# A change to a kernel

A Trainium2 kernel in raw Bass. Each change is traced through the code before it is run; then its result is given, and at the end why.

## The inputs

From the reference program:

~~~python
D_MODEL = 1024
BATCH = 1
SEQ = 512
DEPTH = 1
NSA_HEADS = 8
NSA_KV_GROUPS = 2
NSA_HPG = NSA_HEADS // NSA_KV_GROUPS
NSA_HEAD_DIM = 64
CMP_BLOCK = 32
CMP_STRIDE = 16
CMP_HIDDEN = 256
SLC_BLOCK = 64
SLC_COUNT = 16
WINDOW = 512
Q_BLOCK = 128
ROPE_THETA = 500000.0
ROPE_DIM = NSA_HEAD_DIM // 4
RET_HEADS = 4
RET_HEAD_DIM = 128
RET_CHUNK = 128
RET_ROT_BASE = 10000.0
MLP_HIDDEN = 4 * D_MODEL
NORM_EPS = 1e-6
NEG = -1e30
BIG = 1e30
NSA_Q_W = NSA_HEADS * NSA_HEAD_DIM
NSA_KV_W = NSA_KV_GROUPS * NSA_HEAD_DIM
RET_W = RET_HEADS * RET_HEAD_DIM
IN_SIZES = (NSA_Q_W, NSA_KV_W, NSA_KV_W, NSA_KV_W, NSA_KV_W, NSA_KV_W, NSA_KV_W, 3 * NSA_HEADS,
            RET_W, RET_W, RET_W, RET_W, D_MODEL, D_MODEL)
IN_WIDTH = sum(IN_SIZES)
DEPTH_2 = 2
N_A_LAYERS = DEPTH_2 // 2
N_B_LAYERS = DEPTH_2 - N_A_LAYERS
MLSTM_HEADS = 8
MLSTM_QK_DIM = D_MODEL // 2 // MLSTM_HEADS
MLSTM_V_DIM = D_MODEL // MLSTM_HEADS
MLSTM_CHUNK = 64
MLSTM_IN = sum(MLSTM_SPLITS)
D_FF = 2816
def setup_inputs(seed=0):
    out = dict(first_inputs(seed))
    for name, value in second_inputs(seed + 1).items():
        if name != "x":
            out[name + "_2"] = value
    return out
def setup_inputs(seed=0):
    import zlib
    import numpy as np
    out = dict(_drawn_inputs(seed))
    spreads = {}
    factors = {'cmp_pos_k': 8.0}
    for name, (base, spread) in spreads.items():
        noise = np.random.default_rng([zlib.crc32(name.encode()), seed]).standard_normal(out[name].shape)
        drawn = base * np.exp(spread * noise) if base else spread * noise
        out[name] = __import__('jax').numpy.asarray(drawn.astype(out[name].dtype))
    for name, factor in factors.items():
        out[name] = (out[name] * factor).astype(out[name].dtype)
    return out
~~~

## The kernel

This version passes the check below. Parts that the changes do not touch are left out, as marked.

~~~python
from contextlib import ExitStack
import numpy as np
import concourse.bass as bass
from concourse import mybir
F32, F32R = mybir.dt.float32, mybir.dt.float32r
BF16, I32 = mybir.dt.bfloat16, mybir.dt.int32
ACT = mybir.ActivationFunctionType
ALU = mybir.AluOpType
AX_X = mybir.AxisListType.X
P = 128
S = 512
D = 1024
KT = D // P
TT = S // P
# ... lines 15 to 17 left out
NEG = -1e30
# ... lines 19 to 26 left out
MH, MK, MV = 8, 64, 128
FH, FD = 16, 64
# ... lines 29 to 40 left out
        self.sem = sem
        self.n = 0
def shape_constants():
# ... lines 44 to 67 left out
    at, off = {}, 0
    for k, v in c.items():
        at[k] = (off, off + v.shape[1])
# ... lines 71 to 88 left out
    f.update(mqk=(4, [(KT, 256)]), mg=(1, [(KT, 128)]), mv=(4, [(4, 512)]), mo=(4, [(4, 512)]), mout=(4, [(4, 512)]))
# ... lines 90 to 97 left out
def packed_weights(inputs):
# ... lines 99 to 108 left out
    def rows(name, a, start, groups):
# ... lines 110 to 148 left out
def build(nc, io, at):
    top = ExitStack()
    with top:
        def sb(ctx, name, shape, dt=F32):
            return ctx.enter_context(nc.sbuf_tensor(name, shape, dt))
        def tally(name):
            return Tally(top.enter_context(nc.semaphore(name)))
# ... lines 156 to 159 left out
        with ExitStack() as same:
            a_plain = sb(same, "a_plain", [P, KT, S])
        a_hi = sb(top, "a_hi", [P, KT, S], F32R)
        a_lo = sb(top, "a_lo", [P, KT, S], F32R)
# ... lines 164 to 166 left out
        ident_b = sb(top, "ident_b", [P, P], BF16)
        bias_b = sb(top, "bias_b", [P, P], BF16)
        work4 = sb(top, "work4", [P, 4, S])
        sq, y_part = ([work4[:, 2 * n + r, :] for r in range(2)] for n in range(2))
        with ExitStack() as same:
            gain_row = sb(same, "gain_row", [P, D])
        total = sb(top, "total", [P, S])
# ... lines 174 to 178 left out
        post_col = sb(top, "post_col", [P, TT])
        part_col = sb(top, "part_col", [P, TT])
        conv = sb(top, "conv", [P, 4, 88])
        sizes = (KT * S, KT * S, KT * S, TT * MH * (MV + 1))
        with ExitStack() as same:
            big = [sb(same, f"big{i}", [P, n]) for i, n in enumerate(sizes)]
# ... lines 185 to 191 stand in the diff
            fx_first = sb(same, "fx_first", [P, 4, S], F32R)
        with ExitStack() as same:
            sb(same, "shared_front", [P, 4096])
            pos_i = sb(same, "pos_i", [P, S], I32)
        shared = sb(top, "shared", [P, SHARED])
        neg_max, row_sum = ([sb(top, f"{n}{r}", [P, 4]) for r in range(3)] for n in ("neg_max", "row_sum"))
# ... lines 198 to 200 left out
        def big_tiles(i, first=0, tiles=KT, dt=F32):
            src = big[i] if dt == F32 else big_halves[i]
            return src[:, first * S:(first + tiles) * S].rearrange("p (k s) -> p k s", s=S)
        bank = [top.enter_context(nc.psum_tensor(f"bank{i}", [P, 512], F32)) for i in range(8)]
        def cst(name):
            return const[:, at[name][0]:at[name][1]]
        ident = cst("ident")
# ... lines 208 to 211 left out
        products_done, evacuated = tally("products_done"), tally("evacuated")
        rows_done, rows_out = tally("rows_done"), tally("rows_out")
        part_ready, part_used = tally("part_ready"), tally("part_used")
        gelu_ready, tapped = tally("gelu_ready"), tally("tapped")
        hid_ready, first_out = tally("hid_ready"), tally("first_out")
# ... lines 217 to 219 left out
        sums_ready, root_ready, inv_ready, spread_ready = (tally(n) for n in ("sums_ready", "root_ready", "inv_ready", "spread_ready"))
        halves_done, half_out = tally("halves_done"), tally("half_out")
        gains_in, weights_in = tally("gains_in"), tally("weights_in")
        positions_in, high_staged, den_ready = (tally(n) for n in ("positions_in", "high_staged", "den_ready"))
        scaled, updated, split_hi_done, split_lo_done = (tally(n) for n in ("scaled", "updated", "split_hi_done", "split_lo_done"))
        turned, turned_out, turned_hi = tally("turned"), tally("turned_out"), tally("turned_hi")
        keys_staged = tally("keys_staged")
        staged, scores_ready, max_ready, probs_ready = (tally(n) for n in ("staged", "scores_ready", "max_ready", "probs_ready"))
        probs_turned, probs_copied, out_ready, out_done = (tally(n) for n in ("probs_turned", "probs_copied", "out_ready", "out_done"))
        bias_row_in = [tally(f"bias_row_in{r}") for r in range(2)]
        bias_row_used = tally("bias_row_used")
        logits_ready = tally("logits_ready")
# ... lines 232 to 237 stand in the diff
        gain_row_in, y_taken, y_squared, y_gained, post_rooted = (tally(n) for n in ("gain_row_in", "y_taken", "y_squared", "y_gained", "post_rooted"))
        x_updated, pre_rooted, x_normed, rows_turned, plain_kept = (tally(n) for n in ("x_updated", "pre_rooted", "x_normed", "rows_turned", "plain_kept"))
        x_turned, x_copied = tally("x_turned"), tally("x_copied")
        stored = tally("stored")
        LEAD = 32
        led = [products_done, evacuated, rows_done, rows_out, part_ready, part_used, hi_ready, lo_ready, scores_ready,
               max_ready, probs_ready, probs_turned, probs_copied, out_ready, out_done, staged, keys_staged, bias_row_used,
               logits_ready, gap_ready, decay_ready, head_gated, weighted, gelu_ready, tapped, hid_ready,
# ... lines 246 to 248 left out
        third_w = [a_lo[:, 4 * n:4 * n + 4, :].rearrange("p k s -> p (k s)") for n in range(2)]
# ... lines 250 to 282 left out
        def hi_part(act, spec, nxt, b, q, m, half=None):
# ... lines 284 to 303 left out
            act.activation(dst[0][:, cols], raw[slot][:, cols], ACT.Copy).then_inc(hi_half_ready.sem if half == 0 else hi_ready.sem, 1)
        def lo_part(dve, spec, nxt, b, q, m, half=None):
# ... lines 306 to 316 left out
            if (nxt if beyond else spec).stacked:
                w, src = (x[:, 0:n].rearrange("p (k c) -> p k c", c=P)[:, :, P // 2:P] for x in (dst[0], raw[slot]))
                dve.tensor_tensor(w, src, w.bitcast(F32), ALU.subtract).then_inc(lo_ready.sem, 1)
# ... lines 320 to 329 left out
        def finish(spec):
# ... lines 331 to 336 left out
        def none(eng, b, slot, m):
# ... lines 338 to 402 left out
        def dense(name, chunks, early_dve=none, late_dve=none, early_act=none, late_act=none, tile_ready=None,
# ... lines 404 to 541 left out
        def dense_rows(name, evac_dve=None, evac_act=None, late_dve=none, late_act=none, between=None, xs=None, tile_ready=None):
# ... lines 543 to 546 left out
            def rows(fn):
# ... lines 548 to 553 left out
                            eng.wait_ge(rows_done.sem, m["rows"] + g * (TT - 1) + t + 1)
# ... lines 555 to 592 left out
        a_tiles = [(a_hi[:, k, :], a_lo[:, k, :]) for k in range(KT)]
        def two_chunks(xs):
            return [[[(k * 256 + c * P, x) for k, x in enumerate(xs)] for c in range(2)]]
# ... lines 596 to 660 left out
        def add_and_split(vec, also=None):
# ... lines 662 to 700 left out
            def count():
# ... lines 702 to 719 left out
        def rows_post(name, y, post, xs, ready, low_bank, add, pre, ahead_act=next_weights, ahead_dve=next_weights,
# ... lines 721 to 839 left out
            def high_pair(act, pair):
                for i, k in enumerate(order):
# ... lines 842 to 845 left out
                    act.activation(a_hi[:, k, 2 * P * pair:2 * P * (pair + 1)], turn_banks[k // 2][:, cols], ACT.Copy,
                                   scale=pre(k)).then_inc(split_hi_done.sem, 1)
# ... lines 848 to 1001 left out
        def first_tiles():
# ... lines 1003 to 1007 left out
            b_pool = pool_step.n
            def sync(sp):
                sp.dma_start(gains[:, :], io["gains"]).then_inc(gains_in.sem, 16)
                n = SLOT // 2
                def tile(k):
                    sp.dma_start(xT[:, k, :], io["x_tiles"][:, k, :]).then_inc(x_in[k].sem, 16)
# ... lines 1014 to 1021 left out
                sp.dma_start(const[:, :], io["const"]).then_inc(inputs_in[1].sem, 16)
                sp.dma_start(conv[:, :, :], io["conv"]).then_inc(inputs_in[3].sem, 16)
            def gpsimd(pool):
                pool.memset(ident_b[:, :], 0.0).then_inc(warm_ready.sem, 1)
                for t in led:
                    pool.sem_inc(t.sem, LEAD)
                pool.memset(mean_of[:, :], 1.0 / D).then_inc(pool_step.sem, 1)
                pool.memset(warm[:, :], 1.0).then_inc(pool_step.sem, 1)
                pool.memset(one[:, :], 1.0).then_inc(pool_step.sem, 1)
            def ahead_act(act, second_block):
                act.dma_start(xT[:, 0, :], io["x_tiles"][:, 0, :]).then_inc(x_in[0].sem, 16)
                act.wait_ge(pool_step.sem, b_pool + 3)
# ... lines 1034 to 1038 left out
                def square(k):
# ... lines 1040 to 1042 left out
                    act.activation(sq[k % 2][:, :], xT[:, k, :], ACT.Square).then_inc(squared.sem, 1)
                def high_half(b, half):
                    act.wait_ge(((first_half_in, raw_loaded[0]), (second_half_in, raw_loaded[1]))[b][half].sem, 16)
                    cols = columns_of(SLOT, half)
                    act.activation(w_hi[b][:, cols], raw[b][:, cols], ACT.Copy).then_inc((hi_half_ready, hi_ready)[half].sem, 1)
# ... lines 1048 to 1065 left out
            def ahead_dve(dve, second_block):
# ... lines 1067 to 1071 left out
                def low_half(b, half):
                    dve.wait_ge((hi_half_ready, hi_ready)[half].sem, (0, LEAD)[half] + b + 1)
                    cols = columns_of(SLOT, half)
                    dve.tensor_tensor(w_lo[b][:, cols], raw[b][:, cols], w_hi[b][:, cols].bitcast(F32),
                                      ALU.subtract).then_inc((lo_half_ready, lo_ready)[half].sem, 1)
# ... lines 1077 to 1088 left out
                low_half(1, 0)
                low_half(1, 1)
                for k in range(3, KT):
                    total_of(k)
                second_block(None, 2)
                dve.wait_ge(inputs_in[1].sem, 16)
# ... lines 1095 to 1100 stand in the diff
                pe.wait_ge(warm_ready.sem, 1)
                for n in range(WARM):
                    pe.matmul(bank[7][:, 0:P], ident_b[:, :], ident_b[:, :], start=True, stop=True)
            def end_of_first(pe):
                pe.wait_ge(pool_step.sem, b_pool + 3)
                total_mean(b_sum, KT)(pe)
# ... lines 1107 to 1119 left out
        def scaled_to(dst, scale=1.0):
            def early(dve, b, slot, m):
# ... lines 1122 to 1128 left out
                ins.then_inc(evacuated.sem, 1)
            return early
        def copy_to(dst):
            def early(dve, b, slot, m):
# ... lines 1133 to 1135 left out
                ins.then_inc(evacuated.sem, 1)
            return early
        def add_to(dst):
            def early(dve, b, slot, m):
# ... lines 1140 to 1143 left out
                ins.then_inc(evacuated.sem, 1)
            return early
        def scaled_by(dst, scale):
            def early(dve, b, slot, m):
                dve.wait_ge(products_done.sem, m["prod"] + b + 1)
                for c in range(2):
                    ins = dve.tensor_scalar(dst[:, bass.ds(b * 2 + c, 1), :], bank[2 * slot + c][:, None, :], scale, None, ALU.mult)
                ins.then_inc(evacuated.sem, 1)
            return early
        def positions_load(pos_i):
            def sync(sp):
                sp.dma_start(pos_i[:, :], io["positions"][0:1, :].broadcast_to([P, S])).then_inc(positions_in.sem, 16)
            return {"sync": sync}
        def rope_tables(work, pos_i, freq, cos, sin):
            ang, turns, rest = work
            a0 = at["angles"][0]
            b_a, b_d = tables_act.n, tables_dve.n
            def dve_part(dve):
                dve.wait_ge(positions_in.sem, 16)
                if b_a:
                    dve.wait_ge(tables_act.sem, b_a)
# ... lines 1165 to 1177 left out
                dve.wait_ge(tables_dve.sem, b_d + 1)
# ... lines 1179 to 1181 left out
            def act_part(act):
                act.wait_ge(tables_dve.sem, b_d + 1)
                act.activation(sin[:, :], rest[:, :], ACT.Sin).then_inc(tables_act.sem, 1)
                act.wait_ge(tables_dve.sem, b_d + 2)
                act.activation(cos[:, :], turns[:, :], ACT.Sin).then_inc(tables_act.sem, 1)
                act.wait_ge(tables_act.sem, b_a + 1)
                act.activation(sin[:, :], sin[:, :], ACT.Copy, scale=const[:, a0 + freq + 1:a0 + freq + 2]).then_inc(tables_act.sem, 1)
            tables_act.n += 3
            tables_dve.n += 2
            return dve_part, act_part
        def rotate(dve, x, swapped_x, cos, sin):
            like = list(x.shape)
            dve.tensor_tensor(x, x, cos[:, None, :].broadcast_to(like), ALU.mult)
# ... lines 1195 to 1201 stand in the diff
            probs_t = [lent[0:2], lent[2:4]]
            def turned_keys(p, e, j):
                return probs_t[p][e][:, j, j * P:S] if j < 3 else probs_t[p][e][:, 1, 0:P]
            score_bank, turn_bank, out_bank = bank[0:4], bank[4:6], (bank[7], bank[6])
            b_st, b_s, b_m, b_p, b_hi = staged.n, scores_ready.n, max_ready.n, probs_ready.n, high_staged.n
            b_n, b_t, b_c, b_o, b_d = weighted.n, probs_turned.n, probs_copied.n, out_ready.n, out_done.n
            b_e, b_ro, b_cd = free
            heads = [slice(64 * e, 64 * e + 64) for e in range(2)]
            held = [space(n) for n in range(pairs)]
            once = 2 if static else 0
            each = 1 if static else 2
# ... lines 1213 to 1217 left out
            def members(u):
                return [(i, (i + 1) * P, at) for i, at in GROUPS[u % G]]
            def parts_until(u):
                return 2 * (TT * (u // G) + sum(len(x) for x in GROUPS[:u % G]))
            def prob(u, e):
                return probs[2 * (u % 3) + e]
            def column(x, u, r, e):
                return x[u % 3][:, 2 * r + e:2 * r + e + 1]
# ... lines 1226 to 1228 left out
            def last_of(u):
                return u is not None and u % G == G - 1
            def tensor(pe):
                def score(u):
                    n = u // G
                    q, k = held[n]
                    out = [score_bank[2 * (u % 2) + e] for e in range(2)]
                    if u < 2:
                        pe.wait_ge(evacuated.sem, b_e - 1 + u)
# ... lines 1238 to 1255 stand in the diff
                        pe.wait_ge(rows_out.sem, b_ro)
                        pe.wait_ge(cmp_dve.sem, b_cd)
                    pe.wait_ge(weighted.sem, b_n + parts_until(u + 1))
                    for e in range(2):
                        if u >= 1:
                            pe.wait_ge(probs_copied.sem, b_c + 2 * u + e - 1)
                        for i, w, at in members(u):
                            for j in range(at, at + w, P):
                                last = pe.transpose(turn_bank[e][:, j:j + P], prob(u, e)[:, j:j + P], ident)
                        last.then_inc(probs_turned.sem, 1)
                def values(u):
                    n, p = u // G, u // G % 2
                    pe.wait_ge(probs_copied.sem, b_c + 2 * u + 2)
                    if n >= 2:
                        pe.wait_ge(out_done.sem, b_d + (n // 2 if together else n - 1))
                    out = out_bank[0 if together else p]
                    vals = v_of(n)
                    for j in range(TT):
                        for e in range(2):
                            rows = slice(64 * e, 64 * e + 64)
# ... lines 1276 to 1287 left out
            def stage_low(dve, n):
                for r, (st, src) in enumerate(stagings(n)):
                    dve.wait_ge(high_staged.sem, b_hi + once + n * each + r + 1)
                    dve.tensor_tensor(st[1], src, st[0].bitcast(F32), ALU.subtract).then_inc(staged.sem, 1)
            def begin_dve(dve):
                if static:
                    for p in range(2):
                        k = held[p][1]
                        dve.wait_ge(high_staged.sem, b_hi + p + 1)
                        dve.tensor_tensor(k[1], k_of(p), k[0].bitcast(F32), ALU.subtract).then_inc(staged.sem, 1)
# ... lines 1298 to 1310 stand in the diff
                    dve.wait_ge(probs_ready.sem, b_p + parts_until(u + 1))
                    dve.reciprocal(row_sum[u % 3][:, 0:count], row_sum[u % 3][:, 0:count])
                    dve.drain()
                    for r, (i, w, at) in enumerate(members(u)):
                        for e in range(2):
                            x, scale = prob(u, e)[:, at:at + w], column(row_sum, u, r, e)
                            if factor is None:
                                ins = dve.tensor_scalar(x, x, scale, None, ALU.mult)
                            else:
                                ins = dve.tensor_scalar(x, x, scale, factor(n, e, i), ALU.mult, ALU.mult)
                            ins.then_inc(weighted.sem, 1)
                def take(u):
# ... lines 1323 to 1328 left out
                    finish(dve, n, out_bank[0 if together else p]).then_inc(out_done.sem, 1)
# ... lines 1330 to 1339 left out
            def stage_high(act, n):
                if n == 1:
                    act.wait_ge(evacuated.sem, b_e)
                elif n >= 2:
                    act.wait_ge(scores_ready.sem, b_s + G * (n - 1))
                for st, src in stagings(n):
                    act.activation(st[0], src, ACT.Copy).then_inc(high_staged.sem, 1)
            def begin_act(act):
                if static:
                    for p in range(2):
                        act.activation(held[p][1][0], k_of(p), ACT.Copy).then_inc(high_staged.sem, 1)
                stage_high(act, 0)
# ... lines 1352 to 1363 stand in the diff
                    if n >= 2:
                        act.wait_ge(out_ready.sem, b_o + n - 1)
                    for e in range(2):
                        act.wait_ge(probs_turned.sem, b_t + 2 * u + e + 1)
                        for i, w, at in members(u):
                            if i == 3:
                                act.activation(turned_keys(p, e, 3), turn_bank[e][:, 3 * P:4 * P], ACT.Copy)
                            m = min(i + 1, 3)
                            last = act.activation(probs_t[p][e][:, 0:m, i * P:(i + 1) * P],
                                                  turn_bank[e][:, at:at + m * P].rearrange("p (j t) -> p j t", t=P), ACT.Copy)
# ... lines 1374 to 1398 left out
        def first_projections(o, vg, gate, tables, first_attention):
# ... lines 1400 to 1411 left out
            b_pool = pool_step.n
            def clear(pool):
                pool.memset(work4[:, 2:4, :], 0.0).then_inc(pool_step.sem, 1)
                pool.memset(o[:, 0:3, :], 0.0).then_inc(pool_step.sem, 1)
                pool.memset(v_blk[:, :, :, :], 0.0).then_inc(pool_step.sem, 1)
# ... lines 1417 to 1422 left out
            def swaps(pool):
                pool.wait_ge(pool_step.sem, b_pool + 3)
                pool.wait_ge(evacuated.sem, e_q + 2)
                partners(pool, 1, q_swapped[:, :, :], qk[:, 0:4, :])
                pool.wait_ge(tables_act.sem, 3)
                pool.memset(blk[:, :, :, :, NC:CB], 0.0).then_inc(pool_step.sem, 1)
                pool.wait_ge(evacuated.sem, e_q + 4)
                partners(pool, 2, k_swapped[:, 1:3, :], qk[:, 6:8, :])
            def first_swap(act, b, slot, m):
                if b == 0:
                    act.wait_ge(pool_step.sem, b_pool + 3)
                    act.wait_ge(evacuated.sem, e_q + 3)
# ... lines 1435 to 1452 left out
            def halves_swapped(pe):
                pe.wait_ge(evacuated.sem, e_q + 3)
                pe.wait_ge(rotated.sem, b_rot + 1)
                pe.matmul(bank[0][:, :], cst("swap_ret"), qk[:, 4, :], start=True, stop=True)
                pe.matmul(bank[1][:, :], cst("swap_ret"), qk[:, 5, :], start=True, stop=True).then_inc(cmp_pe.sem, 1)
            def hidden(pe):
                pe.wait_ge(evacuated.sem, e_q + 4)
                pe.wait_ge(pool_step.sem, b_pool + 4)
                lag = 6
                for n in range(CB // 2 + lag):
                    for s, j in ((0, n), (1, n - lag)):
                        if j == 0:
                            pe.wait_ge(inputs_in[1 + s].sem, b_in[1 + s] + 16)
                            pe.wait_ge(cmp_dve.sem, d0 + s + 1)
# ... lines 1467 to 1532 left out
            def softmax(dve):
# ... lines 1534 to 1543 left out
                for g in range(KV):
# ... lines 1545 to 1553 left out
                    dve.tensor_tensor(sc[:, g, :, :, :], sc[:, g, :, :, :], coef[:, g, :, :, None].broadcast_to([P, TT, 4, CB]),
                                      ALU.mult).then_inc(cmp_dve.sem, 1)
            def probs_copied_dve(dve):
                for g in range(KV):
                    dve.wait_ge(cmp_pe.sem, p0 + 9 + g)
                    dve.tensor_copy(probs_t[:, g, :], bank[5 + g][:, :]).then_inc(cmp_dve.sem, 1)
            def outputs_copied(dve):
# ... lines 1561 to 1563 left out
                last.then_inc(cmp_dve.sem, 1)
# ... lines 1565 to 1567 left out
            def hidden_copies(act):
                act.wait_ge(cmp_pe.sem, p0 + 4)
                turned_hid = bank[5][:, 0:2 * P].rearrange("p (t s g c) -> p t s g c", t=2, s=2, c=CB)
                act.activation(hid_k[:, :, :, :], turned_hid[:, :, 0, :, :], ACT.Copy).then_inc(cmp_act.sem, 1)
# ... lines 1572 to 1574 left out
            def exponentials(act):
                for g in range(KV):
                    act.wait_ge(cmp_dve.sem, d0 + 5 + g)
                    act.activation(sc[:, g, :, :, :], sc[:, g, :, :, :], ACT.Exp).then_inc(cmp_act.sem, 1)
            def small_loads(sp):
                for s, n in enumerate(("cmp_pos_k", "cmp_pos_v")):
                    sp.dma_start(pe_rows[:, s, :], io[n][0].rearrange("(j l) d -> j (l d)", l=2)).then_inc(inputs_in[0].sem, 16)
                for s, n in enumerate(("cmp_k_w2", "cmp_v_w2")):
                    sp.dma_start(w2[:, s, :, :], io[n][0].rearrange("(t p) d -> p t d", p=P)).then_inc(second_in.sem, 16)
            def large_loads(sp):
                for s, n in enumerate(("cmp_k_w1", "cmp_v_w1")):
                    sp.dma_start(w1[s][:, :, :], io[n][0].rearrange("(j p) n -> p j n", p=P)).then_inc(inputs_in[1 + s].sem, 16)
# ... lines 1587 to 1618 left out
            attention_stage, begin_exp, begin_dve = first_attention((evacuated.n + 4, b_rows, cmp_dve.n))
            def ahead_act(act, second_block):
                second_block()
                hidden_copies(act)
                act.wait_ge(rows_out.sem, b_rows)
# ... lines 1624 to 1647 left out
        def nsa(o, vg, gate, free):
            qk = big_tiles(0)
            space = [big_tiles(1, 4 * r, 4, F32R) for r in range(2)]
            def factor(n, e, i):
                col = 3 * (n // 2) + 12 * e + n % 2 + 1
                return gate[:, i, col:col + 1]
            def finish(dve, n, out):
                dst = o[:, n // 2, :]
                return dve.tensor_tensor(dst, out[:, :], dst, ALU.add)
# ... lines 1657 to 1663 stand in the diff
            cat_hi, cat_lo = big_tiles(0, dt=F32R), big_tiles(1, dt=F32R)
            swapped_q, swapped_k = big_tiles(0, 4, 4), big_tiles(1, 4, 4)
            h = [qk[:, n, :].rearrange("p (t d) -> p t d", d=RD) for n in range(RH)]
            wts, decay = [region(2048 * e, TT, S) for e in range(2)], [region(4096 + S * e, S) for e in range(2)]
            b_att, b_done = out_ready.n, out_done.n
            b_rot = rotated.n
            b_hi, b_lo = split_hi_done.n, split_lo_done.n
            b_w0, b_table = weighted.n, tables_act.n
            def transfers(pool):
# ... lines 1673 to 1676 left out
                for n in range(RH):
                    if n >= 2:
                        pool.wait_ge(weighted.sem, b_w0 + TT * (n - 1))
                    pool.dma_start(decay[n % 2], io["decay"][:, n, :]).then_inc(decays_in[n % 2].sem, 16)
            def split_act(act):
                act.wait_ge(out_done.sem, b_done)
                for k in range(4):
                    act.activation(cat_hi[:, k, :], o[:, k, :], ACT.Copy).then_inc(split_hi_done.sem, 1)
            def split_dve(dve):
                for k in range(4):
                    dve.wait_ge(split_hi_done.sem, b_hi + k + 1)
                    dve.tensor_tensor(cat_lo[:, k, :], o[:, k, :], cat_hi[:, k, :].bitcast(F32), ALU.subtract).then_inc(split_lo_done.sem, 1)
# ... lines 1689 to 1703 left out
            b_hg, b_r, b_t, b_th, b_to, b_rows, b_a = head_gated.n, root_ready.n, turned.n, turned_hi.n, turned_out.n, rows_out.n, act_step.n
# ... lines 1705 to 1709 left out
            def scores(pe, n, tiles):
                if n == 0:
                    pe.wait_ge(rotated.sem, b_rot + 2)
                    pe.wait_ge(rows_out.sem, b_rows)
# ... lines 1714 to 1745 left out
            def gate(dve, n):
                dve.wait_ge(out_done.sem, b_od + n + 1)
                dve.wait_ge(act_step.sem, b_a + 1)
# ... lines 1749 to 1752 left out
            def low_turned(dve, n):
                dve.wait_ge(turned_hi.sem, b_th + n + 1)
                dve.tensor_tensor(cat_lo[:, 4 + n, :], turn_bank[n][:, :], cat_hi[:, 4 + n, :].bitcast(F32), ALU.subtract).then_inc(turned_out.sem, 1)
# ... lines 1756 to 1761 left out
            def roots(act, r):
                x = slice(2 * r, 2 * r + 2)
                act.wait_ge(out_done.sem, b_od + 2 * r + 2)
                act.activation(root[:, x, :], ssq[:, x, :], ACT.Sqrt, scale=1.0 / RD, bias=EPS).then_inc(root_ready.sem, 1)
# ... lines 1766 to 1857 left out
        def mixing(rows, sigs, b_gate, begin):
# ... lines 1859 to 1906 left out
            add_dve, split_dve, split_act, count, b_sum, ready = add_and_split(lambda k: gain(1, k))
# ... lines 1908 to 1910 left out
        def mlp(rows, spare, h_hi, h_lo, b_sum, ready):
# ... lines 1912 to 1938 left out
                for g in range(4):
                    b_hid, b_part = hid_ready.n, part_ready.n
# ... lines 1941 to 1951 left out
                    else:
                        add_dve, split_dve, split_act, count, b_sum, ready = add_and_split(
# ... lines 1954 to 1956 left out
                first = {"vector": lambda dve: dve.tensor_tensor(final_pre[:, :], gains[:, 2 * KT:3 * KT], gains[:, 3 * KT:4 * KT], ALU.mult)}
# ... lines 1958 to 2013 left out
        def mlstm(ctx, b_sum, ready, rows, spare):
# ... lines 2015 to 2024 left out
            lf, ig, t1, t2, fsum, mrun, one = (rows[n // 2][0:MH, n % 2, :] for n in range(7))
# ... lines 2026 to 2048 left out
            b_a, b_d, b_p, b_st = act_step.n, dve_step.n, pe_step.n, rows_stored.n
# ... lines 2050 to 2107 left out
            b_t, b_th, b_to = turned.n, turned_hi.n, turned_out.n
            b_row = [t.n for t in bias_row_in]
# ... lines 2110 to 2123 left out
                pool.dma_start(io["row_scratch"][0:MH, :], t2[:, :]).then_inc(rows_stored.sem, 16)
# ... lines 2125 to 2128 left out
                    pool.dma_start(m_row[n % 2], io["row_scratch"][n:n + 1, :].broadcast_to([P, S])).then_inc(bias_row_in[n % 2].sem, 16)
# ... lines 2130 to 2334 left out
            def gates_out(act, u):
                g, t = u // TT, u % TT
                if t < TT - 1:
                    act.wait_ge(rows_done.sem, m["rows"] + g * (TT - 1) + t + 1)
                else:
                    act.wait_ge(products_done.sem, m["prod"] + 2 * g + 2)
                act.activation(og_all[:, 4 * g:4 * g + 4, t, :], bank[t % 2][:, :].rearrange("p (h d) -> p h d", d=MV), ACT.Tanh,
                               scale=half_col[:, t:t + 1]).then_inc(rows_out.sem, 1)
# ... lines 2343 to 2414 left out
        def ffn(l, begin, y, u, z, free):
                h_hi, h_lo = big_tiles(1, dt=F32R), big_tiles(2, dt=F32R)
                h_tiles = [(h_hi[:, k, :], h_lo[:, k, :]) for k in range(KT)]
                b_pool = pool_step.n
                def margins(pool):
                    free(pool)
                    for r in range(2):
                        pool.memset(u[r][:, :, 0:2], 0.0).then_inc(pool_step.sem, 1)
                pool_step.n += 2
                stages = [{"gpsimd": margins, "vector": lambda dve: dve.wait_ge(pool_step.sem, b_pool + 2)}]
                for g, (f0, n) in enumerate(FG):
# ... lines 2426 to 2429 left out
                    def first_tap(act, b, slot, m, tap=tap):
                        act.wait_ge(first_out.sem, m["first"] + b + 1)
                        act.wait_ge(hid_ready.sem, m["hid"] + 2 * b - 2)
# ... lines 2433 to 2437 left out
                    def late_act(act, b, slot, m, tap=tap, first_tap=first_tap):
                        if not second(slot, m):
                            first_tap(act, b, slot, m)
                        act.wait_ge(evacuated.sem, m["evac"] + b + 1)
# ... lines 2442 to 2445 left out
                        act.wait_ge(hid_ready.sem, m["hid"] + 2 * b + 1)
                        act.activation(h_hi[:, bass.ds(b, 1), :], z[slot][:, 0:1, :], ACT.Copy).then_inc(part_ready.sem, 1)
                    def early_dve(dve, b, slot, m):
# ... lines 2449 to 2456 left out
                        dve.tensor_copy(u[slot][:, 1, 2:S + 2], bank[home(b, slot, m) + 1][:, :]).then_inc(evacuated.sem, 1)
                    def late_dve(dve, b, slot, m, tap=tap):
                        dve.wait_ge(first_out.sem, m["first"] + b + 1)
                        for c in range(2):
                            if c == 1:
                                dve.wait_ge(evacuated.sem, m["evac"] + b + 1)
# ... lines 2463 to 2469 left out
                        dve.tensor_tensor(z[slot][:, 0, :], z[slot][:, 0, :], z[slot][:, 1, :], ALU.mult).then_inc(hid_ready.sem, 1)
                        dve.wait_ge(hid_ready.sem, m["hid"] + 2 * b + 1)
                        dve.wait_ge(part_ready.sem, m["part"] + b + 1)
                        dve.tensor_tensor(h_lo[:, bass.ds(b, 1), :], z[slot][:, 0:1, :], h_hi[:, bass.ds(b, 1), :].bitcast(F32),
                                          ALU.subtract).then_inc(hid_ready.sem, 1)
                    b_hid, b_part = hid_ready.n, part_ready.n
# ... lines 2476 to 2483 left out
                    up_ready = (lambda b_hid, b_part: lambda k: ((part_ready.sem, b_part + k + 1), (hid_ready.sem, b_hid + 2 * k + 2)))(b_hid, b_part)
# ... lines 2485 to 2491 left out
        def fox(y, begin, small):
                gT = y
                with ExitStack() as inner:
                    kT, qT = big_tiles(1), big_tiles(2)
                    v = big[3][:, 0:TT * FH * FD].rearrange("p (t n) -> p t n", t=TT)
                    with ExitStack() as tmp:
                        bias = sb(tmp, "fx_bias", [FH, 1])
                        lf, t1, t2, one = (x[0:FH, :] for x in small)
                        b_in = inputs_in[0].n
                        inputs_in[0].n += 16
                        def bias_load(sp):
                            sp.dma_start(bias[:, :], io["kv_b_f_2"].rearrange("(h a) -> h a", a=1)).then_inc(inputs_in[0].sem, 16)
                        def v_rows(dve, grp, t):
                            return dve.tensor_copy(v[:, t, bass.ds(grp * 512, 512)], bank[4 + t][:, :])
                        def f_rows(dve, b, slot, m):
                            dve.wait_ge(products_done.sem, m["prod"] + b + 1)
                            dve.tensor_copy(lf[:, :], bank[2 * slot][64:64 + FH, :])
                            dve.drain()
# ... lines 2510 to 2522 stand in the diff
                            dve.drain()
                            dve.tensor_scalar(lf[:, :], lf[:, :], bias[:, 0:1], None, ALU.add)
                            dve.drain()
                            sig_begin(dve)
                        def gate_sums(dve, b, slot, m):
                            if b == 0:
# ... lines 2529 to 2560 stand in the diff
                                ins = act.activation(gT[:, b * 2 + c, :], bank[2 * slot + c][:, :], ACT.Sigmoid)
                            ins.then_inc(evacuated.sem, 1)
                        stage, ready = split_gained(lambda k: gain(4, k), y)
                        stages.append(stage)
                        stages.append(dense("fg", two_chunks(a_tiles), none, none, none, gates_act, tile_ready=ready))
                def space(n):
                    if n == 0:
                        return [[fx_first[:, r + h, :] for h in range(2)] for r in (0, 2)]
# ... lines 2569 to 2578 stand in the diff
                        act.wait_ge(out_done.sem, b_done + k + 1)
                        act.activation(a_hi[:, k, :], gT[:, k, :], ACT.Copy).then_inc(split_hi_done.sem, 1)
                def split_low(dve, tiles):
                    for k in tiles:
                        dve.wait_ge(split_hi_done.sem, b_hi + k + 1)
# ... lines 2584 to 2595 stand in the diff
                b_out = out_ready.n
                return stages + more, begin, lambda pool: pool.wait_ge(out_ready.sem, b_out)
        y = big_tiles(0)
        o, vg, gate = region(0, 4, S), region(5120, TT, 280), region(6240, TT, GATES)
        tables = [region(6336 + S * n, S) for n in range(2)]
        sigs = [work4[:, 0:2, :], work4[:, 2:4, :], region(5120, 2, S), region(5120 + 2 * S, 2, S)]
        stages = first_projections(o, vg, gate, tables, lambda free: nsa(o, vg, gate, free))
# ... lines 2603 to 2605 left out
        rows = [x[:, 0:2 * S].rearrange("p (c s) -> p c s", s=S) for x in flat]
        u, z = [x[:, :].rearrange("p (c s) -> p c s", s=S + 2) for x in flat[0:2]], rows[2:4]
        spare = region(8 * (S + 2), 2, S), region(8 * (S + 2) + 2 * S, 4, S)
        with ExitStack() as ctx:
# ... lines 2610 to 2613 left out
            more, begin, free = mlstm(ctx, *sums, rows, spare)
# ... lines 2615 to 2617 left out
            more, begin, free = fox(y, begin, [x[:, n, :] for x in spare for n in range(2)])
# ... lines 2619 to 2625 left out
def kernel(**inputs):
# ... lines 2627 to 2629 left out
    packed, at, decay = shape_constants()
    arrays, io = {}, {}
    def give(name, a):
        arrays[f"in_{name}"] = a
        io[name] = nc.dram_tensor(f"in_{name}", a.shape, mybir.dt.from_np(a.dtype), kind="ExternalInput").ap()
# ... lines 2635 to 2646 left out
    io["row_scratch"] = nc.dram_tensor("row_scratch", (FH, S), F32, kind="Internal").ap()
    give("post_gains", np.ascontiguousarray(np.concatenate([np.asarray(inputs["norm_mix_post_2"]), np.asarray(inputs["norm_ffn_post_2"])], 0)))
    io["out"] = nc.dram_tensor("out_x", (S, D), F32, kind="ExternalOutput").ap()
# ... lines 2650 to 2652 left out
~~~

## The check

Each version is built for the chip and then run in the instruction-level simulator with its race detector on. The run must end, and the outputs must be finite and agree with the reference within bounds. A version can fail by a data race, a semaphore race, a deadlock, NaN or inf, wrong values, a read of memory that it has not written, or a refusal by the build. The simulator fills memory that was never written with NaN and refuses most reads of bytes that still belong to an earlier tile.

## Change 1, to the kernel above

~~~diff
--- before.py
+++ after.py
@@ -185,7 +185,8 @@
         big_halves = [sb(top, f"big_halves{i}", [P, n], F32R) for i, n in enumerate(sizes)]
         SHARED = 7424
         with ExitStack() as same:
-            parts, sel = sb(same, "fx_parts", [P, S], BF16), sb(same, "fx_sel", [P, FH * P], BF16)
+            fx_bias_first = sb(same, "fx_bias_first", [P, 2, S])
+            sb(same, "fx_unused", [P, 256])
             fx_probs_t = [sb(same, f"fx_probs_t{n}", [P, 3, S]) for n in range(4)]
         with ExitStack() as same:
             sb(same, "shared_probs", [P, 4352])
@@ -232,6 +233,7 @@
         gap_ready, decay_ready, head_gated, weighted = (tally(n) for n in ("gap_ready", "decay_ready", "head_gated", "weighted"))
         act_step, dve_step, pe_step, pool_step = (tally(n) for n in ("act_step", "dve_step", "pe_step", "pool_step"))
         rows_stored = tally("rows_stored")
+        key_bias_in = [tally(f"key_bias_in{n}") for n in range(3)]
         cmp_pe, cmp_dve, cmp_act, tables_dve, tables_act = (tally(n) for n in ("cmp_pe", "cmp_dve", "cmp_act", "tables_dve", "tables_act"))
         swapped, decays_in = [tally(f"swapped{n}") for n in range(5)], [tally(f"decays_in{r}") for r in range(2)]
         rotated, second_in = tally("rotated"), tally("second_in")
@@ -1095,6 +1097,8 @@
                 dve_root(dve)
             def constants(dve):
                 dve.tensor_copy(ident_b[:, :], ident)
+                dve.memset(total[:, 0:S - P], 0.0)
+                dve.tensor_copy(total[:, S - P:S], cst("causal_bias"))
                 dve.tensor_copy(bias_b[:, :], cst("causal_bias"))
                 dve.wait_ge(inputs_in[3].sem, 16)
             def warm_up(pe):
@@ -1195,7 +1199,7 @@
             dve.tensor_tensor(swapped_x, swapped_x, sin[:, None, :].broadcast_to(like), ALU.mult)
             dve.drain()
             return dve.tensor_tensor(x, x, swapped_x, ALU.add)
-        def attention(turns_n, q_of, k_of, v_of, static, space, factor, finish, together, lent, probs, free, key_bias=None, ends=None):
+        def attention(turns_n, q_of, k_of, v_of, static, space, factor, finish, together, lent, probs, free, bias_of, bias_ready=None, causal=False, ends=None):
             GROUPS = (((0, 0), (1, P)), ((2, 0),), ((3, 0),))
             G, LAG, pairs = len(GROUPS), 3, 2 * turns_n
             groups = G * pairs
@@ -1238,18 +1242,18 @@
                     if u % G == 0:
                         pe.wait_ge(staged.sem, b_st + staged_for(n))
                     if u >= 2:
-                        pe.wait_ge(probs_ready.sem, b_p + parts_until(u - 1))
+                        pe.wait_ge(max_ready.sem, b_m + 2 * (u - 1))
                     for a, b in ((0, 0), (0, 1), (1, 0)):
                         for i, w, at in members(u):
                             for e in range(2):
-                                pe.matmul(out[e][:, at:at + w], q[a][heads[e], i * P:(i + 1) * P], k[b][heads[e], 0:w],
-                                          start=a == 0 and b == 0 and at == 0, stop=False)
-                    if key_bias is not None:
+                                last = pe.matmul(out[e][:, at:at + w], q[a][heads[e], i * P:(i + 1) * P], k[b][heads[e], 0:w],
+                                                 start=a == 0 and b == 0 and at == 0,
+                                                 stop=not causal and a == 1 and (i, at) == GROUPS[u % G][-1])
+                    if causal:
                         for i, w, at in members(u):
-                            key_bias(pe, [x[:, at:at + w] for x in out], n, w)
-                    for i, w, at in members(u):
-                        for e in range(2):
-                            last = pe.matmul(out[e][:, at + i * P:at + w], ident_b[:, :], bias_b[:, :], start=False, stop=(i, at) == GROUPS[u % G][-1])
+                            for e in range(2):
+                                last = pe.matmul(out[e][:, at + i * P:at + w], ident_b[:, :], bias_b[:, :], start=False,
+                                                 stop=(i, at) == GROUPS[u % G][-1])
                     last.then_inc(scores_ready.sem, 1)
                 def turn(u):
                     if u == 0:
@@ -1298,13 +1302,15 @@
                 stage_low(dve, 0)
             def vector(dve):
                 def maximum(u):
+                    if bias_ready is not None and u % G == 0:
+                        dve.wait_ge(*bias_ready(u // G))
                     dve.wait_ge(scores_ready.sem, b_s + u + 1)
                     if u >= 3:
-                        dve.wait_ge(probs_ready.sem, b_p + parts_until(u - 2))
+                        dve.wait_ge(probs_turned.sem, b_t + 2 * u - 4)
                     for e in range(2):
                         for r, (i, w, at) in enumerate(members(u)):
-                            last = dve.tensor_reduce(column(neg_max, u, r, e), score_bank[2 * (u % 2) + e][:, at:at + w], AX_X, ALU.max,
-                                                     negate=True)
+                            last = dve.tensor_tensor_reduce(prob(u, e)[:, at:at + w], score_bank[2 * (u % 2) + e][:, at:at + w], bias_of(u // G, e, i),
+                                                            -1.0, -3 * NEG, ALU.add, ALU.min, column(neg_max, u, r, e))
                         last.then_inc(max_ready.sem, 1)
                 def weigh(u):
                     n, count = u // G, 2 * len(members(u))
@@ -1352,12 +1358,10 @@
                 act.activation(warm[:, :], one[:, :], ACT.Exp)
             def scalar(act):
                 def exponential(u):
-                    if u >= 3:
-                        act.wait_ge(probs_turned.sem, b_t + 2 * u - 4)
                     for e in range(2):
                         act.wait_ge(max_ready.sem, b_m + 2 * u + e + 1)
                         for r, (i, w, at) in enumerate(members(u)):
-                            act.activation(prob(u, e)[:, at:at + w], score_bank[2 * (u % 2) + e][:, at:at + w], ACT.Exp,
+                            act.activation(prob(u, e)[:, at:at + w], prob(u, e)[:, at:at + w], ACT.Exp, scale=-1.0,
                                            bias=column(neg_max, u, r, e), accum_out=column(row_sum, u, r, e)).then_inc(probs_ready.sem, 1)
                 def copy(u):
                     n, p = u // G, u // G % 2
@@ -1657,7 +1661,7 @@
             return attention(HQ // 2, lambda n: qk[:, n // 2, :], lambda n: qk[:, 6 + n % 2, :], lambda n: vg[:, :, n % 2 * P:n % 2 * P + P], True,
                              lambda n: [[x[:, r + n % 2, :] for x in space] for r in (0, 2)], factor, finish, True,
                              [big_tiles(3, 3 * e, 3) for e in range(2)] + [region(2048 + 1536 * e, 3, S) for e in range(2)],
-                             sq + y_part + [big_tiles(3)[:, r, :] for r in (6, 7)], free)
+                             sq + y_part + [big_tiles(3)[:, r, :] for r in (6, 7)], free, lambda n, e, i: total[:, (TT - 1 - i) * P:S])
         def retention(o, tables, sigs):
             qk = big_tiles(2)
             vg = big[3][:, 0:TT * 2 * RH * RD].rearrange("p (t g n) -> p t g n", t=TT, g=2)
@@ -2510,13 +2514,8 @@
                             dve.tensor_tensor(lf[:, :], bank[2 * slot][0:FH, :], lf[:, :], ALU.add).then_inc(evacuated.sem, 1)
                         stages = [{"sync": bias_load}]
                         stages.append(dense("fk", two_chunks(a_tiles), copy_to(kT), **begin))
-                        b_a, b_d, b_pool = act_step.n, dve_step.n, pool_step.n
+                        b_a, b_d = act_step.n, dve_step.n
                         sig_begin, sig_log, sig_end = log_sigmoid(lf[:, :], t1[:, :], t2[:, :], b_a, b_d)
-                        b_hid = hid_ready.n
-                        def clear(pool):
-                            pool.wait_ge(hid_ready.sem, b_hid)
-                            pool.memset(parts[:, :], 0.0).then_inc(pool_step.sem, 1)
-                            pool.memset(sel[:, :], 0.0).then_inc(pool_step.sem, 1)
                         def gate_bias(dve, b, slot, m):
                             dve.memset(one[:, :], 1.0)
                             dve.wait_ge(inputs_in[0].sem, b_in + 16)
@@ -2529,32 +2528,31 @@
                                 sig_end(dve)
                                 dve.tensor_tensor_scan(t2[:, :], one[:, :], lf[:, :], 0.0, ALU.mult, ALU.add)
                                 dve.drain()
-                                dve.tensor_scalar(t1[:, :], t2[:, :], -1.0, None, ALU.mult)
-                                dve.wait_ge(pool_step.sem, b_pool + 1)
-                                dve.drain()
-                            else:
-                                rows = slice(32 * (b - 1), 32 * (b - 1) + FH)
-                                dve.tensor_copy(parts[rows, :], t1[:, :])
-                                dve.drain()
-                                if b < 3:
-                                    dve.tensor_copy(t2[:, :], parts[rows, :])
-                                    dve.drain()
-                                    dve.tensor_tensor(t1[:, :], t1[:, :], t2[:, :], ALU.subtract)
-                                    dve.drain()
+                                dve.tensor_scalar(t1[:, :], t2[:, :], -1.0, None, ALU.mult).then_inc(dve_step.sem, 1)
                         def gate_logs(act, b, slot, m):
                             if b == 0:
                                 sig_log(act)
-                                act.wait_ge(pool_step.sem, b_pool + 2)
-                            else:
-                                rows = slice(32 * (b - 1), 32 * (b - 1) + FH)
-                                act.activation(sel[rows, :].rearrange("p (h q) -> p h q", q=P),
-                                               ident[0:FH, 0:FH, None].broadcast_to([FH, FH, P]), ACT.Copy)
-                        stages.append({"gpsimd": clear})
+                        b_row, b_in_bias = rows_stored.n, [t.n for t in key_bias_in]
+                        def bias_tile(n):
+                            return fx_bias_first[:, :, :] if n == 0 else a_lo[:, 4 + 2 * (n % 2):6 + 2 * (n % 2), :].bitcast(F32)
+                        def bias_loaded(n):
+                            return (0, 1) if n == 0 else (1 + n % 2, (n + 1) // 2)
+                        def bias_rows(pool, n):
+                            for e in range(2):
+                                head = 2 * n + e
+                                pool.dma_start(bias_tile(n)[:, e, :], io["row_scratch"][head:head + 1, :].broadcast_to([P, S])).then_inc(
+                                    key_bias_in[bias_loaded(n)[0]].sem, 16)
+                        def first_bias_rows(pool):
+                            pool.wait_ge(dve_step.sem, b_d + 2)
+                            pool.dma_start(io["row_scratch"][:, :], t1[:, :]).then_inc(rows_stored.sem, 16)
+                            pool.wait_ge(rows_stored.sem, b_row + 16)
+                            bias_rows(pool, 0)
+                        rows_stored.n += 16
                         act_step.n += 1
-                        dve_step.n += 1
-                        pool_step.n += 2
+                        dve_step.n += 2
                         stages.append(dense("ff", [[[(k * P, a_tiles[k]) for k in range(KT)]]], f_rows, gate_bias))
                         stages.append(dense_rows("fv", evac_dve=v_rows, late_dve=gate_sums, late_act=gate_logs))
+                        stages.append({"gpsimd": first_bias_rows})
                         def gates_act(act, b, slot, m):
                             act.wait_ge(products_done.sem, m["prod"] + b + 1)
                             for c in range(2):
@@ -2569,10 +2567,19 @@
                     return [[x[:, r + n % 2, :] for x in (a_hi, a_lo)] for r in (0, 2)]
                 def finish(dve, n, out):
                     return dve.tensor_tensor(gT[:, n, :], out[:, :], gT[:, n, :], ALU.mult)
-                def key_bias(pe, out, n, w):
-                    for e in range(2):
-                        head = (2 * n + e) * P
-                        pe.matmul(out[e], sel[:, head:head + P], parts[:, 0:w], start=False, stop=False)
+                def bias_ready(n):
+                    which, count = bias_loaded(n)
+                    return key_bias_in[which].sem, b_in_bias[which] + 32 * count
+                b_max, b_evac = max_ready.n, evacuated.n
+                def next_bias_rows(pool):
+                    for n in range(1, FH // 2):
+                        if n < 3:
+                            pool.wait_ge(evacuated.sem, b_evac + 4)
+                        else:
+                            pool.wait_ge(max_ready.sem, b_max + 2 * 3 * (n - 1))
+                        bias_rows(pool, n)
+                for n in range(FH // 2):
+                    key_bias_in[bias_loaded(n)[0]].n += 32
                 b_hi, b_lo, b_done = split_hi_done.n, split_lo_done.n, out_done.n
                 def split_high(act):
                     for k in range(KT):
@@ -2584,12 +2591,15 @@
                         dve.tensor_tensor(a_lo[:, k, :], gT[:, k, :], a_hi[:, k, :].bitcast(F32), ALU.subtract).then_inc(split_lo_done.sem, 1)
                 attend, begin_act, begin_dve = attention(
                     FH // 4, lambda n: qT[:, n, :], lambda n: kT[:, n, :], lambda n: v[:, :, n * P:(n + 1) * P], False, space, None, finish, False,
-                    fx_probs_t, sq + y_part + [a_plain[:, r, :] for r in (4, 5)], (evacuated.n + 4, rows_out.n, cmp_dve.n), key_bias,
-                    lambda dve: split_low(dve, range(KT - 1)))
+                    fx_probs_t, sq + y_part + [a_plain[:, r, :] for r in (4, 5)], (evacuated.n + 4, rows_out.n, cmp_dve.n),
+                    lambda n, e, i: bias_tile(n)[:, e, 0:(i + 1) * P], bias_ready, True, lambda dve: split_low(dve, range(KT - 1)))
+                def begin_high(act):
+                    act.wait_ge(rows_stored.sem, b_row + 16)
+                    begin_act(act)
                 def begins(begin):
                     return lambda eng, b, slot, m: begin(eng) if b == 2 else None
-                stages.append(dense("fq", two_chunks(a_tiles), scaled_by(qT, float(FD) ** -0.5), begins(begin_dve), none, begins(begin_act)))
-                stages += [attend, {"scalar": split_high, "vector": lambda dve: split_low(dve, [KT - 1])}]
+                stages.append(dense("fq", two_chunks(a_tiles), scaled_by(qT, float(FD) ** -0.5), begins(begin_dve), none, begins(begin_high)))
+                stages += [attend, {"gpsimd": next_bias_rows}, {"scalar": split_high, "vector": lambda dve: split_low(dve, [KT - 1])}]
                 split_hi_done.n += KT
                 split_lo_done.n += KT
                 more, begin = rows_post("fout", y, 1, a_tiles, halves_ready(b_hi, b_lo), 0, False, lambda k: gain(8, k))
~~~

### Trace

1. The diff, hunk by hunk.
 - Overlay: `parts`, `sel` become `fx_bias_first` [P,2,S] plus a 256-column filler.
 - Three new tallies `key_bias_in`.
 - `constants` fills `total` with zeros and the causal block.
 - `attention` takes `bias_of`, `bias_ready`, `causal`.
 - `score` waits on `max_ready`, and the key-bias matmul goes.
 - `maximum` becomes `tensor_tensor_reduce`, writing `prob`, with a wait on `probs_turned`.
 - `exponential` works in place, with scale -1 and no `probs_turned` wait.
 - nsa passes a slice of `total`.
 - fox drops the pool memsets and splits, stores `t1` to `row_scratch`, and loads broadcast rows.
 - fox adds `next_bias_rows`, `begin_high` and new stages.

2. Overlay bytes. Before: 512·2 + 2048·2 = 5120. After: 4096 + 1024 = 5120. With four `fx_probs_t` of 6144 bytes the sum is 29696 = 7424·4, exactly `SHARED`. `fx_probs_t` keeps its address and nothing grows.

3. Arithmetic. `prob` = -(score + bias), and the accumulator is the minimum starting from `-3 * NEG` = 3e30, so it holds the negated maximum. A masked element is about 1e30, below 3e30, and every row has its diagonal. The exponential of -1·prob plus `neg_max` is exp(s - max), and a masked element gives 0. All finite. VectorE has one PSUM input (score) and one SBUF input, so the Trainium skill's limit of one PSUM tensor input per VectorE instruction holds. Output and inputs are fp32.

4. The nsa slice. For i=0 `total[:, 384:512]` has width 128 and is the causal block; for i=1, 256:512 is 128 zeros then the block; for i=3 it is the whole row. Widths equal w = (i+1)·P. Since `bias_b` went through an identity matmul, orientation agrees.

5. Is `total` still wanted when `constants` writes it? `constants` reads `ident` from `const`, which needs the wait on `inputs_in[1]`; in `ahead_dve` that follows the last `total_of(k)`, with `dve_root` after it. It also overwrites `ident_b`, which the PE warm-up reads, so it already has to follow PE work. PE reads `total` in `total_mean`, whose result the root needs. The call site and the body of `dve_root` are left out, as are any later uses of `total`. The printed lines show no user between there and nsa, and `add_and_split` comes after attention. No fault is shown.

6. Score stop flags. Group 0 without causal: (0,0) starts at column 0 and clears the bank bits; (1,128) has start False and overwrites clear bits. Stop falls at a=1 on the last member, in each e. With causal, the identity matmul still closes the bank over `at + i*P : at + w`, 128 columns. `last` is the final e=1 matmul in both forms.

7. Score bank reuse. `score(u)` waits for `b_m + 2 * (u - 1)`; for u=2 that is 2, both maxima of u=0; for u=23, 44, through u=21. Does ACT still read the bank? It now reads `prob`, so DVE is the only reader. Closed.

8. `prob` reuse. `maximum(3)` waits probs_turned b_t+2, both transposes of u=0; u=23 waits 42, through u=20. Those transposes follow `weighted`, which follows `probs_ready`, so the old protection of `neg_max` is included. ACT's removed wait is inherited through `max_ready`.

9. Can that new DVE wait cycle? `turn(u-3)` needs `weigh(u-3)` on the same DVE queue before `maximum(u)`, plus the copy of u-4 on ACT. The DVE, PE and ACT loop bodies are left out. If weigh trailed maximum by three units in the same trip the run would hang; with a lag of one or two it runs. Nothing printed shows a lag of three for weigh. This remains an open risk.

10. First writes of `prob` by DVE instead of ACT. `maximum(0)` waits scores_ready(0), after PE's earlier work and after the staging that ACT did. `a_plain[:, 4]` and 5 share the bytes of `a_hi`, which PE reads in "fq"; `maximum(2)` waits for score 2, later on the in-order PE. At the end `split_high` rewrites `a_hi` after ACT's own copies, which waited for the last transposes. Ordered.

11. fox store. `sig_begin` and its partners account for one `dve_step`; the new `.then_inc` on `t1` gives the second, and `dve_step.n += 2` matches. Pool waits b_d+2, stores [16,512] into `row_scratch` (FH, S), waits b_row+16, then reads rows. This follows the skill's DMA rule that a dependent DMA waits for the first one's full completion increment.

12. `t1` aliasing. `spare` begins at float 4112, so `t1` is 4624..5136. `fx_first` begins at 4352, so its tiles 0 and 1 overlap `t1`. Could ACT staging overwrite `t1` while the store reads it? `begin_high` waits `rows_stored` b_row+16 first, and DVE's `stage_low` waits `high_staged`. Closed. `lf`, `t2` and `one` have DVE/ACT users that finish before.

13. `fx_bias_first` covers floats 0..1024, which is u[0] of the earlier ffn. The removed `hid_ready` wait is replaced by `dve_step`, later on the same DVE queue, after its waits on ACT taps. The following ffn's margins wait `out_ready` at `b_out`, after all pairs. Both ends close.

14. Bias tiles. n=1 uses a_lo tiles 6,7; n=2 uses 4,5; staging for n>=1 uses tiles 0..3. The pool waits evacuated b_evac+4, the last of fq's four blocks, so PE has finished reading `a_lo`. n=3 waits b_max+12, the maxima of pairs 0 and 1; n=7 waits 36, through pair 5, the previous owner. `split_low` rewrites tiles 4..6 on DVE after waiting on `split_hi_done`, which ACT raises after its `max_ready` waits for DVE's reads. The DMA keeps F32 on both sides.

15. Semaphore counts. n=0 uses sem 0 at 32; n=1 sem 2 at 32; n=2 sem 1 at 32; n=3 sem 2 at 64; n=7 sem 2 at 128. A later load on a sem is issued only after the earlier pair was consumed, so no other increment fills a wait. `max_ready` and `evacuated` are counted from `.n`, with LEAD included.

16. Pool progress: the first stage waits on fv's DVE work and on its own store; `next_bias_rows` waits on fq and on maxima already fed. ACT's wait at b=2 of fq depends on none of fq's later blocks. Removed `pool_step` increments and waits leave together.

17. Weighing: no certain fault appears. The riskiest access is ACT's staging over `t1`, closed by `act.wait_ge(rows_stored.sem, b_row + 16)`. What stays open is the loop order of step 9 and hidden uses of `total`. The forecast is a pass, with a hang as the main alternative.

Verdict before the run: it passes the check (chance of passing: 75 in 100).

### Result

The version passed the check. It also gave the right result on a Trainium2 chip.

## Why change 1 passed

A near version failed with a data race:

~~~text
RaceCondition: Single-core race (core 0)
WRITE(fx_first) without proper synchronization with prior op READ(shared) that updates rows_stored to 32, but this WRITE only waited on rows_stored >= 16. The prior op is SDMA packets on SWDGE queue 0 (qPoolDynamic) engines 0,1,2,3,4,5,6,7,8,9,10,11,12,13,14,15 (#25 on engine 0).
Prior Instruction I-6745 :  PL DMACopy wait:S[dve_step]>=5 out=[dt.float32@row_scratch_set:[[512, 16], [1, 512]]] in=[dt.float32@shared_set+4624:[[7424, 16], [1, 512]]] queue=qPoolDynamic mode=Copy oob_is_err=True cce_op=AluOpType.bypass single_packet=False ant_dge_precooked=False  update:S[rows_stored]+=16
[cut]
~~~

From that version to this one:

~~~diff
--- before.py
+++ after.py
@@ -2594,7 +2594,10 @@
                     fx_probs_t, sq + y_part + [a_plain[:, r, :] for r in (4, 5)], (evacuated.n + 4, rows_out.n, cmp_dve.n),
                     lambda n, e, i: bias_tile(n)[:, e, 0:(i + 1) * P], bias_ready, True, lambda dve: split_low(dve, range(KT - 1)))
+                def begin_high(act):
+                    act.wait_ge(rows_stored.sem, b_row + 16)
+                    begin_act(act)
                 def begins(begin):
                     return lambda eng, b, slot, m: begin(eng) if b == 2 else None
-                stages.append(dense("fq", two_chunks(a_tiles), scaled_by(qT, float(FD) ** -0.5), begins(begin_dve), none, begins(begin_act)))
+                stages.append(dense("fq", two_chunks(a_tiles), scaled_by(qT, float(FD) ** -0.5), begins(begin_dve), none, begins(begin_high)))
                 stages += [attend, {"gpsimd": next_bias_rows}, {"scalar": split_high, "vector": lambda dve: split_low(dve, [KT - 1])}]
                 split_hi_done.n += KT
~~~

The easiest place to break is the memory under `t1`. In fox, `t1` is lent from `spare`. The near version's message gives the store's source as `shared_set+4624`, 16 rows of 512, so it covers floats 4624 to 5135 of each row. `fx_first` follows 4352 floats of `shared_probs`, so its 2048 floats start at 4352, and its tiles 0 and 1 overlap `t1`. `stage_high(act, 0)` writes the high parts, tile 0 among them, on ACT while a Pool-queue DMA may still be reading `t1` into `row_scratch`; tile 1 is a low part, which `stage_low` writes on DVE after waiting for `high_staged`.

`begin_high` closes this: `act.wait_ge(rows_stored.sem, b_row + 16)` comes before `begin_act(act)`. The near version passed `begins(begin_act)` directly. Its message names WRITE(fx_first) against the earlier READ(shared) by I-6745, which raises `rows_stored` to 32, while the write had only waited for 16. So `b_row` is 16, and the new wait asks for 32.

The deciding rule comes from the Trainium skill's DMA page: a DMA's data is done only at its full semaphore increment. The message shows that the checker demands the same. Before the change no DMA in fox read `t1`; its printed uses there are on DVE, apart from the call that hands it to `log_sigmoid`, whose body is left out.

The trace in hindsight. Step 12 decided it: it found the `t1`/`fx_first` overlap (4624 to 5136 against a start of 4352) and the wait that closes it; the near version's message confirms both. Step 14's "n=7 waits 36, through pair 5" recounts: 2·3·6 = 36, six pairs of three groups with two increments each. Step 11's two `dve_step` increments fit `b_d + 2`. Steps 5 and 9 rested on left-out lines: other uses of `total`, and the order of weigh and maximum in the DVE loop. The pass settles both for the simulator, and the chip run gave the right result. Step 12's "DVE/ACT users that finish before" also leaned partly on unseen `log_sigmoid` lines.

To carry over. When a change adds a DMA that reads a borrowed scratch buffer, work out that buffer's byte range and check that the next writer of any tensor overlaying it is ordered after that DMA has completed, for instance by waiting for its full completion count, itself or through another engine.
